# Start-up of the first feed-forward block: input load queue, order of norm work, and placement of the constant and parameter loads

A Trainium2 kernel in Tile, reviewed for correctness before it was run.

## The reference

~~~python
import jax, jax.numpy as jnp
from jax import lax
import numpy as np
D_MODEL = 1024
BATCH = 1
SEQ = 256
DEPTH = 2
D_MIX = D_MODEL
HEAD_DIM = 64
N_FOX_HEADS = 4
N_GMLP_GROUPS = 4
N_NSA_HEADS = 4
N_NSA_KV = 1
N_POOL_GROUPS = 4
W_FOX = N_FOX_HEADS * HEAD_DIM
W_GMLP = N_GMLP_GROUPS * HEAD_DIM
W_NSA = N_NSA_HEADS * HEAD_DIM
W_POOL = N_POOL_GROUPS * HEAD_DIM
W_NSA_KV = N_NSA_KV * HEAD_DIM
IN_SPLITS = (W_FOX, W_FOX, W_FOX, N_FOX_HEADS, W_GMLP, W_GMLP, W_NSA, W_NSA_KV, W_NSA_KV, W_NSA_KV, W_NSA_KV, W_NSA_KV, W_NSA_KV, 3 * N_NSA_HEADS, W_POOL)
N_IN = 3 * W_FOX + N_FOX_HEADS + 2 * W_GMLP + W_NSA + 6 * W_NSA_KV + 3 * N_NSA_HEADS + W_POOL
D_FF = 2816
ROPE_THETA = 500000.0
ROPE_DIM = HEAD_DIM // 4
Q_BLOCK = 128
NSA_Q_BLOCK = 64
GMLP_CHUNK = 128
CMP_LEN = 32
CMP_STRIDE = 16
CMP_HIDDEN = 256
SEL_LEN = 64
SEL_TOP = 16
WINDOW = 512
POOL_SIZES = (2, 4, 8, 16)
FFN_RES_WEIGHT = 0.5
EPS = 1e-6
NEG_INF = -1e30
SEL_FORCE = 1e3
kernel_name = 'hybrid_fox_gmlp_nsa_pool_macaron'
F32 = jnp.float32
def rms_norm(x, g):
    xf = x.astype(F32)
    y = xf * lax.rsqrt(jnp.mean(xf * xf, axis=-1, keepdims=True) + EPS)
    return (y * g.astype(F32)).astype(x.dtype)
def swiglu_ffn(x, g, w1, w3, w2):
    h = rms_norm(x, g)
    return (jax.nn.silu(h @ w1) * (h @ w3)) @ w2
def rope_partial(x, pos):
    half = ROPE_DIM // 2
    inv = ROPE_THETA ** (-jnp.arange(half, dtype=F32) * 2.0 / ROPE_DIM)
    ang = pos.astype(F32)[:, None] * inv[None, :]
    cos = jnp.cos(ang)[:, None, :].astype(x.dtype)
    sin = jnp.sin(ang)[:, None, :].astype(x.dtype)
    x1 = x[..., :half]
    x2 = x[..., half:ROPE_DIM]
    return jnp.concatenate([x1 * cos - x2 * sin, x2 * cos + x1 * sin, x[..., ROPE_DIM:]], axis=-1)
def split_mixing_columns(p):
    offs = []
    acc = 0
    for s in IN_SPLITS[:-1]:
        acc += s
        offs.append(acc)
    return jnp.split(p, offs, axis=-1)
def fox_mixer(q, k, v, f_logit, f_bias, g_q, g_k):
    B, T, H, Dh = q.shape
    q = rms_norm(q, g_q)
    k = rms_norm(k, g_k)
    log_f = jax.nn.log_sigmoid((f_logit + f_bias).astype(F32))
    c = jnp.cumsum(log_f, axis=1).transpose(0, 2, 1)
    scale = Dh ** -0.5
    kpos = jnp.arange(T)
    def block(i):
        t0 = i * Q_BLOCK
        q_i = lax.dynamic_slice_in_dim(q, t0, Q_BLOCK, axis=1)
        c_i = lax.dynamic_slice_in_dim(c, t0, Q_BLOCK, axis=2)
        s = jnp.einsum('bqhd,bshd->bhqs', q_i, k).astype(F32) * scale
        s = s + c_i[..., :, None] - c[:, :, None, :]
        qpos = t0 + jnp.arange(Q_BLOCK)
        s = jnp.where(kpos[None, :] <= qpos[:, None], s, NEG_INF)
        p = jax.nn.softmax(s, axis=-1).astype(v.dtype)
        return jnp.einsum('bhqs,bshd->bqhd', p, v)
    o = lax.map(block, jnp.arange(T // Q_BLOCK))
    return o.transpose(1, 0, 2, 3, 4).reshape(B, T, H * Dh)
def gmlp_mixer(u, v, g_v, w_s, b_s):
    B, T, W = u.shape
    G = N_GMLP_GROUPS
    Dg = W // G
    C = GMLP_CHUNK
    u = jax.nn.gelu(u)
    v = rms_norm(jax.nn.gelu(v).reshape(B, T, G, Dg), g_v.reshape(G, Dg))
    vc = v.reshape(B, T // C, C, G, Dg)
    w = w_s * jnp.tril(jnp.ones((C, C), w_s.dtype))
    s = jnp.einsum('gts,bcsgd->bctgd', w, vc) + b_s.T[:, :, None]
    return u * s.reshape(B, T, W)
def compress_kv(kv, pos_emb, w1, w2):
    B, T, Hk, Dh = kv.shape
    nc = (T - CMP_LEN) // CMP_STRIDE + 1
    idx = jnp.arange(nc)[:, None] * CMP_STRIDE + jnp.arange(CMP_LEN)[None, :]
    blocks = kv[:, idx] + pos_emb[None, None, :, None, :]
    flat = blocks.transpose(0, 1, 3, 2, 4).reshape(B, nc, Hk, CMP_LEN * Dh)
    return jax.nn.gelu(flat @ w1) @ w2
def cmp_to_sel_overlap(nc, nsel):
    cs = np.arange(nc) * CMP_STRIDE
    ce = cs + CMP_LEN
    ss = np.arange(nsel) * SEL_LEN
    se = ss + SEL_LEN
    ov = np.clip(np.minimum(ce[:, None], se[None, :]) - np.maximum(cs[:, None], ss[None, :]), 0, None)
    return jnp.asarray(ov / CMP_LEN, dtype=F32)
def nsa_mixer(q, kc, vc, ks, vs, kw, vw, gate_logit, gate_b, g_q, g_kc, g_ks, g_kw,
              pos_k, k_w1, k_w2, pos_v, v_w1, v_w2):
    B, T = q.shape[:2]
    H, Hk, Dh = N_NSA_HEADS, N_NSA_KV, HEAD_DIM
    Hg = H // Hk
    Qb = NSA_Q_BLOCK
    scale = Dh ** -0.5
    pos = jnp.arange(T)
    q = rope_partial(rms_norm(q.reshape(B, T, H, Dh), g_q), pos).reshape(B, T, Hk, Hg, Dh)
    kc, vc, ks, vs, kw, vw = [a.reshape(B, T, Hk, Dh) for a in (kc, vc, ks, vs, kw, vw)]
    nc = (T - CMP_LEN) // CMP_STRIDE + 1
    cmp_end = jnp.arange(nc) * CMP_STRIDE + CMP_LEN - 1
    k_cmp = rope_partial(rms_norm(compress_kv(kc, pos_k, k_w1, k_w2), g_kc), cmp_end)
    v_cmp = compress_kv(vc, pos_v, v_w1, v_w2)
    s = jnp.einsum('btghd,bngd->bghtn', q, k_cmp).astype(F32) * scale
    m_cmp = cmp_end[None, :] <= pos[:, None]
    p_cmp = jnp.where(m_cmp, jax.nn.softmax(jnp.where(m_cmp, s, NEG_INF), axis=-1), 0.0)
    o_cmp = jnp.einsum('bghtn,bngd->btghd', p_cmp.astype(v_cmp.dtype), v_cmp)
    nsel = T // SEL_LEN
    n_top = min(SEL_TOP, nsel)
    imp = jnp.einsum('bghtn,nj->bgtj', p_cmp, cmp_to_sel_overlap(nc, nsel))
    blk = jnp.arange(nsel)[None, :]
    cur = (pos // SEL_LEN)[:, None]
    forced = ((blk == 0) | (blk == cur) | (blk == cur - 1)).astype(F32)
    imp = jnp.where(blk <= cur, imp + SEL_FORCE * forced, NEG_INF)
    top_val, top_idx = lax.top_k(imp, n_top)
    top_ok = top_val > NEG_INF * 0.5
    ks = rope_partial(rms_norm(ks, g_ks), pos)
    ks_blocks = ks.reshape(B, nsel, SEL_LEN, Hk, Dh).transpose(0, 3, 1, 2, 4)
    vs_blocks = vs.reshape(B, nsel, SEL_LEN, Hk, Dh).transpose(0, 3, 1, 2, 4)
    kw_pad = jnp.pad(rope_partial(rms_norm(kw, g_kw), pos), ((0, 0), (WINDOW, 0), (0, 0), (0, 0)))
    vw_pad = jnp.pad(vw, ((0, 0), (WINDOW, 0), (0, 0), (0, 0)))
    bi = jnp.arange(B)[:, None, None, None]
    gi = jnp.arange(Hk)[None, :, None, None]
    m_len = n_top * SEL_LEN
    def block(i):
        t0 = i * Qb
        q_i = lax.dynamic_slice_in_dim(q, t0, Qb, axis=1)
        t_i = t0 + jnp.arange(Qb)
        idx = lax.dynamic_slice_in_dim(top_idx, t0, Qb, axis=2)
        ok = lax.dynamic_slice_in_dim(top_ok, t0, Qb, axis=2)
        k_g = ks_blocks[bi, gi, idx].reshape(B, Hk, Qb, m_len, Dh)
        v_g = vs_blocks[bi, gi, idx].reshape(B, Hk, Qb, m_len, Dh)
        kpos = (idx[..., None] * SEL_LEN + jnp.arange(SEL_LEN)).reshape(B, Hk, Qb, m_len)
        m_s = jnp.repeat(ok, SEL_LEN, axis=-1) & (kpos <= t_i[None, None, :, None])
        s = jnp.einsum('bqghd,bgqmd->bghqm', q_i, k_g).astype(F32) * scale
        p = jax.nn.softmax(jnp.where(m_s[:, :, None], s, NEG_INF), axis=-1)
        o_s = jnp.einsum('bghqm,bgqmd->bqghd', p.astype(v_g.dtype), v_g)
        kw_i = lax.dynamic_slice_in_dim(kw_pad, t0, WINDOW + Qb, axis=1)
        vw_i = lax.dynamic_slice_in_dim(vw_pad, t0, WINDOW + Qb, axis=1)
        wpos = t0 - WINDOW + jnp.arange(WINDOW + Qb)
        d = t_i[:, None] - wpos[None, :]
        m_w = (d >= 0) & (d < WINDOW) & (wpos[None, :] >= 0)
        s = jnp.einsum('bqghd,bsgd->bghqs', q_i, kw_i).astype(F32) * scale
        p = jax.nn.softmax(jnp.where(m_w, s, NEG_INF), axis=-1)
        o_w = jnp.einsum('bghqs,bsgd->bqghd', p.astype(vw_i.dtype), vw_i)
        return o_s, o_w
    o_s, o_w = lax.map(block, jnp.arange(T // Qb))
    o_s = o_s.transpose(1, 0, 2, 3, 4, 5).reshape(B, T, Hk, Hg, Dh)
    o_w = o_w.transpose(1, 0, 2, 3, 4, 5).reshape(B, T, Hk, Hg, Dh)
    g = jax.nn.sigmoid((gate_logit + gate_b).astype(F32)).astype(q.dtype).reshape(B, T, Hk, Hg, 3)
    o = g[..., 0:1] * o_cmp + g[..., 1:2] * o_s + g[..., 2:3] * o_w
    return o.reshape(B, T, H * Dh)
def pool_mixer(z, w_p, scale):
    B, T, W = z.shape
    G = N_POOL_GROUPS
    Dg = W // G
    zf = z.astype(F32)
    cs = jnp.cumsum(zf, axis=1)
    cs = jnp.concatenate([jnp.zeros_like(cs[:, :1]), cs], axis=1)
    win = jnp.repeat(jnp.array(POOL_SIZES, jnp.int32), Dg)
    t = jnp.arange(T)[:, None]
    lo = jnp.maximum(t + 1 - win[None, :], 0)
    lo_sum = jnp.take_along_axis(cs, jnp.broadcast_to(lo[None], (B, T, W)), axis=1)
    cnt = jnp.minimum(t + 1, win[None, :]).astype(F32)
    pooled = ((cs[:, 1:] - lo_sum) / cnt - zf).astype(z.dtype).reshape(B, T, G, Dg)
    y = jnp.einsum('btgd,gde->btge', pooled, w_p)
    return y.reshape(B, T, W) * scale
def setup_inputs(seed: int = 0) -> dict:
    key = jax.random.key(seed)
    ks = list(jax.random.split(key, 40))
    L = DEPTH
    def nrm(shape, scale):
        return jax.random.normal(ks.pop(), shape, F32) * scale
    def gain(shape):
        return 1.0 + 0.02 * jax.random.normal(ks.pop(), shape, F32)
    return {
        'x': nrm((BATCH, SEQ, D_MODEL), 1.0),
        'ffn1_norm': gain((L, D_MODEL)),
        'ffn1_w1': nrm((L, D_MODEL, D_FF), D_MODEL ** -0.5),
        'ffn1_w3': nrm((L, D_MODEL, D_FF), D_MODEL ** -0.5),
        'ffn1_w2': nrm((L, D_FF, D_MODEL), D_FF ** -0.5),
        'mix_norm': gain((L, D_MODEL)),
        'w_in': nrm((L, D_MODEL, N_IN), D_MODEL ** -0.5),
        'w_out': nrm((L, D_MIX, D_MODEL), D_MIX ** -0.5),
        'fox_f_bias': jax.random.uniform(ks.pop(), (L, N_FOX_HEADS), F32, 1.0, 4.0),
        'fox_q_norm': gain((L, HEAD_DIM)),
        'fox_k_norm': gain((L, HEAD_DIM)),
        'gmlp_v_norm': gain((L, W_GMLP)),
        'gmlp_w_s': nrm((L, N_GMLP_GROUPS, GMLP_CHUNK, GMLP_CHUNK), GMLP_CHUNK ** -0.5),
        'gmlp_b_s': gain((L, N_GMLP_GROUPS, GMLP_CHUNK)),
        'nsa_q_norm': gain((L, HEAD_DIM)),
        'nsa_kc_norm': gain((L, HEAD_DIM)),
        'nsa_ks_norm': gain((L, HEAD_DIM)),
        'nsa_kw_norm': gain((L, HEAD_DIM)),
        'nsa_cmp_pos_k': nrm((L, CMP_LEN, HEAD_DIM), 0.1),
        'nsa_cmp_k_w1': nrm((L, CMP_LEN * HEAD_DIM, CMP_HIDDEN), (CMP_LEN * HEAD_DIM) ** -0.5),
        'nsa_cmp_k_w2': nrm((L, CMP_HIDDEN, HEAD_DIM), CMP_HIDDEN ** -0.5),
        'nsa_cmp_pos_v': nrm((L, CMP_LEN, HEAD_DIM), 0.1),
        'nsa_cmp_v_w1': nrm((L, CMP_LEN * HEAD_DIM, CMP_HIDDEN), (CMP_LEN * HEAD_DIM) ** -0.5),
        'nsa_cmp_v_w2': nrm((L, CMP_HIDDEN, HEAD_DIM), CMP_HIDDEN ** -0.5),
        'nsa_gate_bias': nrm((L, 3 * N_NSA_HEADS), 0.02),
        'pool_w': nrm((L, N_POOL_GROUPS, W_POOL // N_POOL_GROUPS, W_POOL // N_POOL_GROUPS), (W_POOL // N_POOL_GROUPS) ** -0.5),
        'pool_scale': gain((L, W_POOL)),
        'ffn2_norm': gain((L, D_MODEL)),
        'ffn2_w1': nrm((L, D_MODEL, D_FF), D_MODEL ** -0.5),
        'ffn2_w3': nrm((L, D_MODEL, D_FF), D_MODEL ** -0.5),
        'ffn2_w2': nrm((L, D_FF, D_MODEL), D_FF ** -0.5),
    }
def reference(x, ffn1_norm, ffn1_w1, ffn1_w3, ffn1_w2, mix_norm, w_in, w_out,
              fox_f_bias, fox_q_norm, fox_k_norm, gmlp_v_norm, gmlp_w_s, gmlp_b_s,
              nsa_q_norm, nsa_kc_norm, nsa_ks_norm, nsa_kw_norm,
              nsa_cmp_pos_k, nsa_cmp_k_w1, nsa_cmp_k_w2, nsa_cmp_pos_v, nsa_cmp_v_w1, nsa_cmp_v_w2,
              nsa_gate_bias, pool_w, pool_scale, ffn2_norm, ffn2_w1, ffn2_w3, ffn2_w2):
    B, T, _ = x.shape
    for l in range(DEPTH):
        x = x + FFN_RES_WEIGHT * swiglu_ffn(x, ffn1_norm[l], ffn1_w1[l], ffn1_w3[l], ffn1_w2[l])
        h = rms_norm(x, mix_norm[l])
        (fq, fk, fv, ff, gu, gv, nq, nkc, nvc, nks, nvs, nkw, nvw, ng, pz) = split_mixing_columns(h @ w_in[l])
        fshape = (B, T, N_FOX_HEADS, HEAD_DIM)
        o_a = fox_mixer(fq.reshape(fshape), fk.reshape(fshape), fv.reshape(fshape), ff,
                        fox_f_bias[l], fox_q_norm[l], fox_k_norm[l])
        o_b = gmlp_mixer(gu, gv, gmlp_v_norm[l], gmlp_w_s[l], gmlp_b_s[l])
        o_c = nsa_mixer(nq, nkc, nvc, nks, nvs, nkw, nvw, ng, nsa_gate_bias[l],
                        nsa_q_norm[l], nsa_kc_norm[l], nsa_ks_norm[l], nsa_kw_norm[l],
                        nsa_cmp_pos_k[l], nsa_cmp_k_w1[l], nsa_cmp_k_w2[l],
                        nsa_cmp_pos_v[l], nsa_cmp_v_w1[l], nsa_cmp_v_w2[l])
        o_d = pool_mixer(pz, pool_w[l], pool_scale[l])
        x = x + jnp.concatenate([o_a, o_b, o_c, o_d], axis=-1) @ w_out[l]
        x = x + FFN_RES_WEIGHT * swiglu_ffn(x, ffn2_norm[l], ffn2_w1[l], ffn2_w3[l], ffn2_w2[l])
    return x
_first_inputs = setup_inputs
def setup_inputs(seed=0):
    import zlib
    import numpy as np
    out = dict(_first_inputs(seed))
    spreads = {}
    factors = {'ffn1_norm': 4.836,
     'mix_norm': 3.369,
     'fox_q_norm': 8.0,
     'fox_k_norm': 8.0,
     'gmlp_v_norm': 8.0,
     'gmlp_b_s': 7.553,
     'nsa_q_norm': 8.0,
     'nsa_kc_norm': 8.0,
     'nsa_ks_norm': 8.0,
     'nsa_kw_norm': 8.0,
     'nsa_cmp_pos_k': 8.0,
     'nsa_cmp_pos_v': 3.397,
     'nsa_gate_bias': 8.0,
     'pool_scale': 5.659,
     'ffn2_norm': 6.221}
    for name, (base, spread) in spreads.items():
        noise = np.random.default_rng([zlib.crc32(name.encode()), seed]).standard_normal(out[name].shape)
        drawn = base * np.exp(spread * noise) if base else spread * noise
        out[name] = __import__('jax').numpy.asarray(drawn.astype(out[name].dtype))
    for name, factor in factors.items():
        out[name] = (out[name] * factor).astype(out[name].dtype)
    return out
_narrow_inputs = setup_inputs
def setup_inputs(seed=0):
    out = dict(_narrow_inputs(seed))
    wider = {'gmlp_v_norm': 4.0,
     'gmlp_b_s': 3.02,
     'nsa_kc_norm': 12.0,
     'nsa_ks_norm': 3.89,
     'nsa_kw_norm': 4.22,
     'nsa_cmp_pos_v': 7.01,
     'nsa_gate_bias': 12.0,
     'pool_scale': 3.02}
    for name, times in wider.items():
        mean = out[name].mean()
        out[name] = (mean + times * (out[name] - mean)).astype(out[name].dtype)
    return out
_drawn_inputs = setup_inputs
def setup_inputs(seed=0):
    import zlib
    import numpy as np
    out = dict(_drawn_inputs(seed))
    spreads = {}
    factors = {}
    for name, (base, spread) in spreads.items():
        noise = np.random.default_rng([zlib.crc32(name.encode()), seed]).standard_normal(out[name].shape)
        drawn = base * np.exp(spread * noise) if base else spread * noise
        out[name] = __import__('jax').numpy.asarray(drawn.astype(out[name].dtype))
    for name, factor in factors.items():
        out[name] = (out[name] * factor).astype(out[name].dtype)
    return out
~~~

## The kernel before

This version passed the check below.

Parts that the change does not touch are left out, as marked.

~~~python
from types import SimpleNamespace
import numpy as np
import concourse.bass as bass
import concourse.tile as tile
from concourse import mybir
from concourse._compat import with_exitstack
F32 = mybir.dt.float32
F32R = mybir.dt.float32r
AF = mybir.ActivationFunctionType
ALU = mybir.AluOpType
AX = mybir.AxisListType
PSUM = bass.MemoryType.PSUM
L = 2
T = 256
D = 1024
DFF = 2816
NM = DFF // 128
EPS = 1e-6
NEG = -1e30
NC = 15
NTILES = 35
_COLS = {}
_o = 0
for _n, _w in (("fq", 256), ("fk", 256), ("fv", 256), ("ff", 4), ("gu", 256), ("gv", 256), ("nq", 256),
               ("kc", 64), ("vc", 64), ("ks", 64), ("vs", 64), ("kw", 64), ("vw", 64), ("ng", 12), ("pz", 256)):
    _COLS[_n] = (_o, _w)
    _o += _w
NIN = _o
_GROUPS = {"A": ("kc", "vc", "gv"), "B": ("nq", "ks", "kw"), "D": ("fv", "vs", "vw", "ff", "ng"), "C": ("fq", "fk")}
_GW = {g: sum(_COLS[n][1] for n in ns) for g, ns in _GROUPS.items()}
_KORD = (2, 3, 6, 7, 4, 5, 0, 1)
def _offsets(items):
    at, o = {}, 0
    for n, w in items:
        at[n] = (o, w)
        o += w
    return at, o
_PAR, _NPAR = _offsets((("mix_g", 8), ("ffn2_g", 8), ("fgq", 1), ("fgk", 1), ("ngain", 384),
                        ("gvn", 256), ("bs", 256), ("bias16", 16), ("pos", 32), ("pscale", 2), ("kcn", 64),
                        ("cw2", 256), ("wsT", 512), ("pw", 256)))
_CON, _NCON = _offsets((("mask", 256),
                        ("rope", 64), ("crope", 32), ("cmask", 32), ("crow", 2), ("eighth", 14),
                        ("band", 1088), ("stack", 16)))
@with_exitstack
def tile_macaron(ctx, tc, xT, g0, const0, consts, params, w13, w2, wA, wB, wD, wC, wE, wcmp, wo, out):
    nc = tc.nc
    def pool(name, bufs, **kw):
        return ctx.enter_context(tc.tile_pool(name=name, bufs=bufs, **kw))
    const = pool("const", 1)
    raws = pool("raw", 3)
    spl = pool("spl", 4)
    wk = pool("wk", 2)
    at = pool("at", 6)
    w1p = pool("w1p", 1)
    tiles = pool("tiles", NTILES)
    banks = pool("banks", 8, space=PSUM)
    def bank_a():
        a = banks.tile([128, 512], F32, name="a", tag="bank")
        return a
    def bank_h():
        h = banks.tile([128, 512], F32, name="h", tag="bank")
        return h
    def s2():
        s = tiles.tile([128, 512], F32, name="s", tag="tile")
        return s
    def halves(s):
        return s.rearrange("p (a n) -> p a n", a=2)
    def split(src, n, cuts=4, loads=1):
        h = spl.tile([128, 2048], F32R)
        lo = spl.tile([128, 2048], F32R)
        r = raws.tile([128, 2048], F32)
        def part(a, b):
            nc.sync.dma_start(r[:, a:b], src[:, a:b])
            for i in range(a, b, n // cuts):
                c = slice(i, min(i + n // cuts, b))
                nc.scalar.activation(h[:, c], r[:, c], AF.Copy)
                nc.vector.tensor_tensor(lo[:, c], r[:, c], h[:, c].bitcast(F32), op=ALU.subtract)
        for i in range(loads):
            part(n * i // loads, n * (i + 1) // loads)
        return (h[:, :n], lo[:, :n]) if loads else (h[:, :n], lo[:, :n], part)
    def split_scaled(src, scale, n=T):
        hl = tiles.tile([128, 2 * n], F32R, name="hl", tag="tile")
        th, tl = hl[:, :n], hl[:, n:]
        if scale is None:
            nc.scalar.activation(th, src, AF.Copy)
            nc.vector.tensor_tensor(tl, src, th.bitcast(F32), op=ALU.subtract)
        else:
            nc.scalar.activation(th, src, AF.Copy, scale=scale)
            nc.vector.scalar_tensor_tensor(tl, src, scale, th.bitcast(F32), op0=ALU.mult, op1=ALU.subtract)
        return th, tl, hl
    def mm3(o, wgt, mov, start, stop):
        nc.tensor.matmul(o, wgt[0], mov[0], start=start, stop=False)
        nc.tensor.matmul(o, wgt[0], mov[1], start=False, stop=False)
        return nc.tensor.matmul(o, wgt[1], mov[0], start=False, stop=stop)
    def mm2(o, wgt, mov, start, stop):
        nc.tensor.matmul(o, wgt[0], mov[2], start=start, stop=False)
        return nc.tensor.matmul(o[:, :T], wgt[1], mov[0], start=False, stop=stop)
    nc.scalar.preload_act_table_set("silu_and_others")
    idle = s2()[:, 0:256]
    nc.vector.memset(idle, 0.0)
    hot = bank_h()
    for _ in range(5):
        nc.tensor.matmul(hot[:, :256], idle[:, :128], idle, start=True, stop=True)
    g0t = const.tile([128, 8 * L], F32)
    x = const.tile([128, 8, T], F32)
    c0t = const.tile([128, 384], F32)
    cst = const.tile([128, _NCON], F32)
    ident, tri1 = c0t[:, 0:128], c0t[:, 128:384]
    tri, ones = tri1[:, 0:128], tri1[:, 128:256]
    def C(name, p=128):
        o, w = _CON[name]
        return cst[0:p, o:o + w]
    mhalf = const.tile([128, 16], F32)
    nc.vector.memset(mhalf, -0.5)
    mask = C("mask")
    nkz = const.tile([128, 2, 2, 256], F32)
    fkz = const.tile([128, 2, 2, 256], F32)
    kcz = const.tile([128, 2, 16], F32)
    vbd = const.tile([128, 2, 128], F32)
    pcm = const.tile([128, 8, 32], F32)
    for tl0 in (nkz, fkz, kcz, vbd, pcm):
        nc.gpsimd.memset(tl0, 0.0)
    rope = C("rope").rearrange("p (a t c) -> p a t c", a=2, t=2)
    def inv_rms(ss, n, width, p=128):
        ms = wk.tile([128, 16], F32)
        nc.gpsimd.tensor_scalar(ms[:p, :width], ss, 1.0 / n, EPS, op0=ALU.mult, op1=ALU.add)
        iv = wk.tile([128, 16], F32)
        nc.gpsimd.tensor_tensor(iv[:p, :width], ms[:p, :width], mhalf[:p, :width], op=ALU.pow)
        return iv[:p, :width]
    class Norm:
        def __init__(self, gain, on_pool=False):
            self.gain, self.xs, self.sq, self.on_pool = gain, [], [], on_pool
        def chunk(self, k):
            self.xs.append(split_scaled(x[:, k, :], self.gain[:, k:k + 1]))
            if k % 2:
                j = s2()
                xk = x[:, k - 1:k + 1, :].rearrange("p a n -> p (a n)")
                if self.on_pool:
                    nc.gpsimd.tensor_tensor(j, xk, xk, op=ALU.mult)
                else:
                    nc.scalar.activation(j, xk, AF.Square)
                self.sq.append(j)
            if k % 4 == 3:
                b, a = self.sq.pop(), self.sq.pop()
                nc.gpsimd.tensor_tensor(a, a, b, op=ALU.add)
                self.sq.append(a)
        def rstd(self):
            a, b = self.sq
            nc.gpsimd.tensor_tensor(a, a, b, op=ALU.add)
            nc.gpsimd.tensor_tensor(a[:, 0:T], a[:, 0:T], a[:, T:2 * T], op=ALU.add)
            p = bank_h()
            for t in range(2):
                nc.tensor.matmul(p[:, t:t + 1], a[:, 128 * t:128 * t + 128], ones[:, 0:1], start=True, stop=True)
            ms = wk.tile([128, 2], F32)
            nc.vector.tensor_scalar(ms, p[:, 0:2], 1.0 / D, EPS, op0=ALU.mult, op1=ALU.add)
            rs = wk.tile([128, 2], F32)
            nc.gpsimd.tensor_tensor(rs, ms, mhalf[:, 0:2], op=ALU.pow)
            return rs
    def finish(k, accs, factor, norm):
        for acc in accs:
            nc.vector.scalar_tensor_tensor(x[:, k, :], acc, factor, x[:, k, :], op0=ALU.mult, op1=ALU.add)
        if norm is not None:
            norm.chunk(k)
        else:
            nc.sync.dma_start(out[:, k, :], x[:, k, :])
    def bcast_rows(rstd):
        p = bank_h()
        for t in range(2):
            nc.tensor.transpose(p[:, 128 * t:128 * t + 128], rstd[:, t:t + 1].to_broadcast([128, 128]), ident)
        rb = wk.tile([128, T], F32)
        nc.vector.tensor_copy(rb, p[:, :T])
        return rb
    def ffn(l, f, norm, gain, at_step):
        first = norm is None
        if first:
            norm = Norm(g0t, True)
        w13s, hid, w2s, st = {}, {}, {}, {}
        def up_products(m, k):
            h, lo = w13s[m]
            for j in range(2):
                c = slice(256 * k + 128 * j, 256 * k + 128 * j + 128)
                ins = mm2(st[m][j], (h[:, c], lo[:, c]), norm.xs[k], k == 0, k == 7)
            return ins
        def up_first():
            parts = []
            for m in range(2):
                st[m] = [bank_h(), bank_h()]
                h, lo, part = split(w13[l, f, m], 2048, loads=0)
                w13s[m] = h, lo
                parts.append(part)
            for a, b in ((0, 1), (1, 2), (2, 4), (4, 6), (6, 8)):
                nc.sync.dma_start(x[:, a:b, :], xT[:, a:b, :])
                if a == 0:
                    nc.sync.dma_start(g0t, g0)
                for k in range(a, b):
                    norm.chunk(k)
                for part in parts:
                    part(256 * a, 256 * b)
                for k in range(a, b):
                    for m in range(2):
                        up_products(m, k)
            for fn in at_step.get(1, ()):
                fn()
        def up(m, mid=None):
            w13s[m] = split(w13[l, f, m], 2048, cuts=4 if m < 3 else 2, loads=2 if first and m == 2 else 1)
            for fn in at_step.get(m, ()):
                fn()
            st[m] = [bank_h(), bank_h()]
            for k in range(8):
                ins = up_products(m, k)
                if k == (1 if first else 3) and mid is not None:
                    with tc.issue_after(ins.ins):
                        mid()
        def act(m):
            hr = halves(s2())
            for j in range(2):
                nc.scalar.activation(hr[:, j, :], st[m][j][:, T:], AF.Copy)
                nc.vector.tensor_tensor(hr[:, j, :], st[m][j][:, :T], hr[:, j, :], op=ALU.add)
            nc.vector.tensor_tensor(hr, hr, st["rb"].unsqueeze(1).to_broadcast([128, 2, T]), op=ALU.mult)
            gt = hr[:, 0, :]
            nc.scalar.activation(gt, gt, AF.Silu)
            nc.vector.tensor_tensor(gt, gt, hr[:, 1, :], op=ALU.mult)
            hid[m] = split_scaled(gt, None)
        def w2_slot(i):
            w2s[i] = split(w2[l, f, i], 2048, cuts=2)
        def down(c):
            acc = bank_a()
            for m in range(NM):
                i, o = divmod(NM * c + m, 16)
                if i not in w2s:
                    w2_slot(i)
                s = slice(128 * o, 128 * o + 128)
                mm2(acc, (w2s[i][0][:, s], w2s[i][1][:, s]), hid[m], m == 0, m == NM - 1)
            return halves(acc)
        def rows():
            st["rb"] = bcast_rows(st["rstd"])
            act(0)
            act(1)
        for m in range(NM):
            if not (first and m < 2):
                up(m, rows if m == 2 else None)
            elif m == 0:
                up_first()
            if m == 1:
                st["rstd"] = norm.rstd()
            if m > 1:
                act(m)
        nxt = None if gain is None else Norm(gain)
        for c in range(8):
            acc = down(c)
            finish(c, (acc[:, 0, :], acc[:, 1, :]), 0.5, nxt)
        return nxt
    def mixer(l, norm, par):
        def Pm(name, p=128):
            o, w = _PAR[name]
            return par[0:p, o:o + w]
        xs = norm.xs
        oT = {}
        e = SimpleNamespace()
        def scales():
            e.rstd = norm.rstd()
            rs8 = wk.tile([128, 2, 14], F32)
            for t in range(2):
                nc.gpsimd.tensor_scalar(rs8[:, t, :], C("eighth"), e.rstd[:, t:t + 1], None, op0=ALU.mult)
            e.rs8 = rs8
        def project(wg, n):
            ps = [bank_a(), bank_a()]
            for q in range(2):
                h, lo = split(wg[q], 4 * n)
                for kk in range(4):
                    k = 4 * q + kk
                    s = slice(n * kk, n * kk + n)
                    for t in range(2):
                        tok = slice(128 * t, 128 * t + 128)
                        mm3(ps[t][:, :n], (xs[k][0][:, tok], xs[k][1][:, tok]), (h[:, s], lo[:, s]), k == 0, k == 7)
            return ps
        def head_scales(ps, nh, width, col):
            hs = wk.tile([128, 2, 8], F32)
            for t in range(2):
                sq = s2()
                nc.scalar.activation(sq[:, :width], ps[t][:, :width], AF.Square, scale=e.rstd[:, t:t + 1])
                nc.vector.tensor_reduce(hs[:, t, :nh], sq[:, :width].rearrange("p (h d) -> p h d", d=64),
                                        op=ALU.add, axis=AX.X)
            hi = wk.tile([128, 2, 8], F32)
            nc.gpsimd.tensor_scalar(hi[:, :, :nh], hs[:, :, :nh], 1.0 / 64, EPS, op0=ALU.mult, op1=ALU.add)
            hr = wk.tile([128, 2, 8], F32, name="hrt")
            nc.gpsimd.tensor_tensor(hr[:, :, :nh], hi[:, :, :nh],
                                    mhalf.rearrange("p (a b) -> p a b", a=2)[:, :, :nh], op=ALU.pow)
            ht = wk.tile([128, 2, 8], F32)
            nc.gpsimd.tensor_tensor(ht[:, :, :nh], hr[:, :, :nh], e.rs8[:, :, col:col + nh], op=ALU.mult)
            return ht
        def head_norm(ps, ht, nh, width):
            nt = [s2(), s2()]
            for t in range(2):
                nc.vector.tensor_tensor(nt[t][:, :width].rearrange("p (h d) -> p h d", d=64),
                                        ps[t][:, :width].rearrange("p (h d) -> p h d", d=64),
                                        ht[:, t, :nh].unsqueeze(2).to_broadcast([128, nh, 64]), op=ALU.mult)
            return nt
        def transposed(blocks):
            p = bank_h()
            for i, b in enumerate(blocks):
                nc.tensor.transpose(p[:, 128 * i:128 * i + 128], b, ident)
            return halves(p)
        def a_proj():
            e.pA = project(wA[l], 384)
        def a_evac():
            kcv = halves(s2())
            gv = halves(s2())
            for t in range(2):
                nc.scalar.activation(kcv[:, t, 0:128], e.pA[t][:, 0:128], AF.Copy, scale=e.rstd[:, t:t + 1])
                nc.vector.tensor_scalar(kcv[:, t, 128:192], e.pA[t][:, 0:64], e.rstd[:, t:t + 1], None, op0=ALU.mult)
                nc.scalar.activation(gv[:, t, :], e.pA[t][:, 128:384], AF.Gelu_apprx_tanh, scale=e.rstd[:, t:t + 1])
            e.kcv, e.gv = kcv, gv
        def cmp_windows():
# ... lines 315 to 317 left out
            bhl = [tiles.tile([128, 512], F32R, name="bhl", tag="tile")[:, 0:32 * NC].rearrange("p (s n) -> p s n", s=16)
# ... lines 319 to 331 left out
        def cmp_hidden(a):
            p = bank_h()
            for q in range(2):
                h, lo = split(wcmp[l, a, q], 2048)
                for s in range(8):
                    cs = slice(256 * s, 256 * s + 256)
                    nc.tensor.matmul(p[0:2 * NC, 0:256], e.bhl[a][:, 8 * q + s, :], h[:, cs],
                                     start=q == 0 and s == 0, stop=False)
                    nc.tensor.matmul(p[0:NC, 0:256], e.bhl[a][:, 8 * q + s, 0:NC], lo[:, cs],
                                     start=False, stop=q == 1 and s == 7)
            hid = wk.tile([32, 256], F32)
            nc.vector.tensor_copy(hid[0:2 * NC, :], p[0:2 * NC, 0:256])
            return hid
        def cmp_gelu(a, hid):
            p = bank_h().rearrange("p (h n) -> p h n", h=2)
            for hb in range(2):
                nc.tensor.matmul(p[:, hb, 0:NC], hid[0:2 * NC, 128 * hb:128 * hb + 128], C("stack", 2 * NC)[:, 0:NC],
                                 start=True, stop=True)
            if a == 0:
                ch = w1p.tile([128, 2, 16], F32)
                nc.scalar.activation(ch[:, :, 0:NC], p[:, :, 0:NC], AF.Gelu_apprx_tanh)
                e.ch = ch
            else:
                chv = w1p.tile([128, 2, 4, 32], F32)
                nc.gpsimd.memset(chv, 0.0)
                for hb in range(2):
                    e.gelu = nc.scalar.activation(chv[:, hb, :, 0:NC], p[:, hb, 0:NC].unsqueeze(1).to_broadcast([128, 4, NC]),
                                         AF.Gelu_apprx_tanh)
                e.chv = chv
        def cmp_out():
# ... lines 362 to 372 left out
            kss = wk.tile([128, 1], F32)
            kcn = w1p.tile([16, 128], F32)
            nc.scalar.activation(kcn[0:NC, 64:128], pkc[0:NC, 0:64], AF.Square, accum_out=kss[0:NC, :])
            kiv = inv_rms(kss[0:NC, :], 64, 1, NC)
            nc.vector.scalar_tensor_tensor(kcn[0:NC, 0:64], pkc[0:NC, 0:64], kiv, Pm("kcn", NC), op0=ALU.mult,
                                           op1=ALU.mult)
            cr = C("crope", NC).rearrange("p (a c) -> p a c", a=2)
            ct = w1p.tile([16, 32], F32)
# ... lines 381 to 392 left out
        def u_proj():
            h, lo = split(wE[l, 0], 2048)
            pu = halves(bank_h())
            for c in range(2):
                for k in range(8):
                    s = slice(256 * k + 128 * c, 256 * k + 128 * c + 128)
                    mm3(pu[:, c, :], (h[:, s], lo[:, s]), xs[k], k == 0, k == 7)
            e.pu = pu
        def u_evac():
# ... lines 402 to 406 left out
        def gate_norm():
            gsq = halves(s2())
            nc.scalar.activation(gsq, e.gv, AF.Square)
            gss = wk.tile([128, 8], F32)
            nc.vector.tensor_reduce(gss, gsq.rearrange("p t (g d) -> p (t g) d", d=64), op=ALU.add, axis=AX.X)
# ... lines 412 to 421 left out
        def gate_mix():
            pg = halves(bank_h())
            for g in range(4):
                rows = slice(64 * (g % 2), 64 * (g % 2) + 64)
                for t in range(2):
                    nc.tensor.matmul(pg[rows, g // 2, 128 * t:128 * t + 128], e.gvn[:, t, 64 * g:64 * g + 64],
                                     e.wsT[:, g, :], start=True, stop=True)
            go = halves(s2())
            bs = Pm("bs").rearrange("p (c n) -> p c n", c=2)
# ... lines 431 to 437 left out
        def z_proj():
            h, lo = split(wE[l, 1], 2048)
            pz = halves(bank_h())
            for t in range(2):
                tok = slice(128 * t, 128 * t + 128)
                for k in range(8):
                    s = slice(256 * k, 256 * k + 256)
                    mm3(pz[:, t, :], (xs[k][0][:, tok], xs[k][1][:, tok]), (h[:, s], lo[:, s]), k == 0, k == 7)
            z = halves(s2())
            for t in range(2):
                nc.scalar.activation(z[:, t, :], pz[:, t, :], AF.Copy, scale=e.rstd[:, t:t + 1])
            e.z = z
        def pool_mix():
            band = C("band").rearrange("p (g n) -> p g n", g=4)
            pp = halves(bank_h())
            for g in range(4):
                o = pp[64 * (g % 2):64 * (g % 2) + 64, g // 2, :]
                zg = slice(64 * g, 64 * g + 64)
                nc.tensor.matmul(o[:, 0:128], e.z[:, 0, zg], band[:, g, 0:128], start=True, stop=False)
                nc.tensor.matmul(o[:, 128:256], e.z[:, 1, zg], band[:, g, 128:256], start=False, stop=False)
                nc.tensor.matmul(o[:, 128:144], e.z[:, 0, zg], band[:, g, 256:272], start=False, stop=True)
            po = halves(s2())
            nc.scalar.activation(po, pp, AF.Copy)
            e.po = po
        def pool_out():
            pw = Pm("pw").rearrange("p (c e) -> p c e", c=2)
            py = halves(bank_h())
            for c in range(2):
                nc.tensor.matmul(py[:, c, :], pw[:, c, :], e.po[:, c, :], start=True, stop=True)
            for c in range(2):
                oT[6 + c] = split_scaled(py[:, c, :], Pm("pscale")[:, c:c + 1])
# ... lines 469 to 472 left out
        def b_post():
            nt = head_norm(e.pB, e.hB, 6, 384)
            nqk = w1p.tile([128, 2, 448], F32)
# ... lines 476 to 478 left out
            ra = w1p.tile([128, 2, 6, 16], F32)
            rc = w1p.tile([128, 2, 6, 16], F32)
# ... lines 481 to 488 left out
        def keys(dst, p, scale):
            for par2 in range(2):
                rows = slice(64 * par2, 64 * par2 + 64)
                nc.scalar.activation(dst[rows, :, par2, :], p[rows], AF.Copy,
                                     scale=1.0 if scale is None else scale[rows])
        def b_heads():
            nqT = halves(s2())
# ... lines 496 to 502 left out
        def d_post():
            v = [s2(), s2()]
            gl = w1p.tile([128, 2, 16], F32)
# ... lines 506 to 510 left out
        def gates():
            gate = w1p.tile([128, 2, 12], F32)
# ... lines 513 to 519 left out
            lf = w1p.tile([128, 2, 4], F32)
# ... lines 521 to 525 left out
        def forget_sums():
            pc = bank_h()
            nc.tensor.matmul(pc[:, 0:4], tri, e.lf[:, 0, :], start=True, stop=True)
            nc.tensor.matmul(pc[:, 4:8], ones, e.lf[:, 0, :], start=True, stop=False)
            nc.tensor.matmul(pc[:, 4:8], tri, e.lf[:, 1, :], start=False, stop=True)
            cc = wk.tile([128, 2, 4], F32)
            nc.vector.tensor_copy(cc.rearrange("p t h -> p (t h)"), pc[:, 0:8])
            ncc = wk.tile([128, 2, 4], F32)
# ... lines 534 to 558 left out
        def cmp_scores():
            p = bank_h()
            for t in range(2):
                for pair in range(2):
                    o = 32 * (2 * t + pair)
                    nc.tensor.matmul(p[:, o:o + 32].rearrange("p (a n) -> p a n", a=2)[:, :, 0:NC],
                                     e.nqT[:, pair, 128 * t:128 * t + 128], kcz[:, :, 0:NC], start=True, stop=True)
            sc = w1p.tile([128, 2, 4, 16], F32)
            nc.vector.tensor_tensor(sc[:, :, :, 0:NC],
# ... lines 568 to 571 left out
            cmx = wk.tile([128, 8], F32)
# ... lines 573 to 575 left out
            csm = wk.tile([128, 8], F32)
            nc.vector.tensor_reduce(csm, sc8, op=ALU.add, axis=AX.X)
            crv = wk.tile([128, 2, 4], F32)
# ... lines 579 to 584 left out
        def cmp_weights():
# ... lines 586 to 589 left out
            pcT = w1p.tile([128, 256], F32)
            nc.scalar.activation(pcT, p[:, 0:256], AF.Copy)
            e.pcT = pcT
        def scores(jb):
            s = bank_h()
            nc.tensor.matmul(s[:, 0:128], jb.q()[:, 0:128], jb.k[:, 0:128], start=True, stop=True)
            nc.tensor.matmul(s[:, 128:384], jb.q()[:, 128:256], jb.k[:, 0:256], start=True, stop=True)
            bias = jb.bias()
            sn = s2()
            nm = at.tile([128, 2], F32)
            sm = at.tile([128, 2], F32)
# ... lines 601 to 606 left out
        def weights(jb):
            rv = at.tile([128, 2], F32)
# ... lines 609 to 619 left out
        def values(jb):
# ... lines 621 to 623 left out
            nc.tensor.matmul(e.acc[rows, 0:256], e.v[0][:, jb.v:jb.v + 64], jb.pT[:, 0:256], start=jb.branch != 2,
                             stop=False)
            nc.tensor.matmul(e.acc[rows, 128:256], e.v[1][:, jb.v:jb.v + 64], jb.pT[:, 256:384], start=False,
                             stop=jb.branch is None)
            if jb.done is not None and jb.branch is not None:
                nc.tensor.matmul(e.acc[:, 0:256], vbd[:, jb.hh // 2, :], e.pcT, start=False, stop=True)
            if jb.done is not None:
                oT[jb.done] = split_scaled(e.acc[:, 0:256], None)
        jobs = []
        for hh in range(4):
            for br in (1, 2):
                jobs.append(SimpleNamespace(
                    hh=hh, branch=br, q=lambda hh=hh: e.nqT[:, hh // 2, :], k=nkz[:, (br - 1) ^ (hh % 2), hh % 2, :],
                    bias=lambda: (mask[:, 128:256], mask), v=192 + 64 * br, first=hh % 2 == 0 and br == 1, pair=hh // 2,
                    done=4 + hh // 2 if hh % 2 and br == 2 else None))
        for hh in range(4):
            jobs.append(SimpleNamespace(
                hh=hh, branch=None, q=lambda hh=hh: e.fqT[:, hh // 2, :], k=fkz[:, hh // 2, hh % 2, :],
                bias=lambda hh=hh: fox_bias(hh), v=64 * hh, first=hh % 2 == 0, pair=hh // 2, done=hh // 2 if hh % 2 else None))
        def attention(i):
            if i < len(jobs):
                scores(jobs[i])
            if 0 <= i - 2 < len(jobs):
                weights(jobs[i - 2])
            if 0 <= i - 4 < len(jobs):
                values(jobs[i - 4])
        def out_part(d, q, accs):
            h, lo = split(wo[l, d, q], 2048)
            for c in range(4):
                for kk in range(4):
                    s = slice(512 * kk + 128 * c, 512 * kk + 128 * c + 128)
                    mm3(accs[c // 2][:, c % 2, :], (h[:, s], lo[:, s]), oT[_KORD[4 * q + kk]],
                        q == 0 and kk == 0 and c % 2 == 0, q == 1 and kk == 3 and c % 2 == 1)
                    yield
        def fill(n):
            for _ in range(n):
                next(filler, None)
        a_proj()
        scales()
        a_evac()
        e.accs = [bank_a(), bank_a()]
        z_proj()
        cmp_windows()
        u_proj()
        gate_norm()
        b_proj()
        b_stats()
        u_evac()
        hk = cmp_hidden(0)
        hv = cmp_hidden(1)
        gate_mix()
        pool_mix()
        cmp_gelu(0, hk)
        cmp_gelu(1, hv)
        b_post()
        cmp_out()
        pool_out()
        cmp_keys()
        b_heads()
        d_proj()
        attention(0)
        d_post()
        attention(1)
        c_proj()
        c_stats()
        gates()
        wacc = [halves(bank_a()), halves(bank_a())]
        filler = out_part(0, 0, wacc)
        forget_sums()
        attention(2)
        attention(3)
        cmp_scores()
        attention(4)
        fill(2)
        c_post()
        cmp_weights()
        fill(2)
        attention(5)
        fill(1)
        c_heads()
        fill(2)
        attention(6)
        fill(2)
        attention(7)
        fill(1)
        attention(8)
        attention(9)
        fill(1)
        attention(10)
        fill(3)
        attention(11)
        fill(2)
        attention(12)
        attention(13)
        attention(14)
        attention(15)
        nxt = Norm(Pm("ffn2_g"))
        fill(16)
        for _ in out_part(0, 1, wacc):
            pass
        for c in range(0, 4, 2):
            for i in range(2):
                finish(c + i, (wacc[c // 2][:, i, :],), 1.0, nxt)
        wacc = [halves(bank_a()), halves(bank_a())]
        for q in range(2):
            for _ in out_part(1, q, wacc):
                pass
        for c in range(0, 4, 2):
            for i in range(2):
                finish(4 + c + i, (wacc[c // 2][:, i, :],), 1.0, nxt)
        return nxt
    norm = None
    for l in range(L):
        par = const.tile([128, _NPAR], F32, name="par")
        steps = {2: [lambda: nc.sync.dma_start(par, params[l])]}
        if l == 0:
            steps[1] = [lambda: nc.sync.dma_start(c0t, const0)]
            steps[3] = [lambda: nc.sync.dma_start(cst, consts)]
        o, w = _PAR["mix_g"]
        norm = ffn(l, 0, norm, par[:, o:o + w], steps)
        norm = mixer(l, norm, par)
        norm = ffn(l, 1, norm, None if l == L - 1 else g0t[:, 8 * l + 8:8 * l + 16], {})
def _constants():
    f = np.float32
    s, t = np.arange(128)[:, None], np.arange(128)[None, :]
    c = {}
    c["mask"] = np.concatenate([np.zeros((128, 128)), np.where(t <= s, 0.0, NEG)], 1)
    first = np.concatenate([np.eye(128), s <= t, np.ones((128, 128))], 1).astype(f)
    inv = f(500000.0) ** (-np.arange(8, dtype=f) * f(2.0) / f(16))
    def tables(pos):
        ang = (pos.astype(f)[:, None] * inv[None, :]).astype(np.float64)
        return np.concatenate([np.cos(ang)] * 2, 1), np.concatenate([-np.sin(ang), np.sin(ang)], 1)
    co, si = tables(np.arange(T))
    c["rope"] = np.stack([co.reshape(2, 128, 16), si.reshape(2, 128, 16)]).transpose(2, 0, 1, 3).reshape(128, 64)
    end = np.arange(NC) * 16 + 31
    co, si = tables(end)
    c["crope"] = np.zeros((128, 32))
    c["crope"][:NC] = np.concatenate([co, si], 1)
    tok = (np.arange(2)[None, :] * 128 + np.arange(128)[:, None])
    cm = np.where(end[None, None, :] <= tok[:, :, None], 0.0, NEG)
    c["cmask"] = np.concatenate([cm, np.zeros((128, 2, 1))], 2).reshape(128, 32)
    c["crow"] = (tok >= 31).astype(f)
    c["eighth"] = np.tile(np.array([0.125] * 4 + [1.0] * 4 + [0.125] * 4 + [1.0] * 2), (128, 1))
    band = np.zeros((128, 4, 272))
    for g, win in enumerate((2, 4, 8, 16)):
        ss, tt = np.arange(T)[:, None], np.arange(T)[None, :]
        m = ((ss <= tt) & (ss > tt - win)) / np.minimum(tt + 1, win) - (ss == tt)
        band[:, g, 0:128] = m[0:128, 0:128]
        band[:, g, 128:256] = m[128:256, 128:256]
        band[:, g, 256:272] = m[0:128, 128:144]
    c["band"] = band.reshape(128, 1088)
    c["stack"] = np.zeros((128, 16))
    c["stack"][0:NC, 0:NC] = c["stack"][NC:2 * NC, 0:NC] = np.eye(NC)
    return first, np.concatenate([np.asarray(c[n], dtype=f).reshape(128, w) for n, (_, w) in _CON.items()], 1)
def _pack(a):
    f = np.float32
    a = {k: np.asarray(v) for k, v in a.items()}
    col = lambda g: g.reshape(L, -1, 128).transpose(0, 2, 1)
    rep = lambda g: np.broadcast_to(g[:, None, :], (L, 128, g.shape[-1]))
    p = {}
    p["mix_g"], p["ffn2_g"] = col(a["mix_norm"]), col(a["ffn2_norm"])
    p["fgq"] = np.tile(a["fox_q_norm"], (1, 2))[:, :, None]
    p["fgk"] = np.tile(a["fox_k_norm"], (1, 2))[:, :, None]
    p["ngain"] = rep(np.concatenate([np.tile(a["nsa_q_norm"], (1, 4)), a["nsa_ks_norm"], a["nsa_kw_norm"]], 1))
    p["gvn"] = rep(a["gmlp_v_norm"])
    p["bs"] = np.repeat(a["gmlp_b_s"].reshape(L, 2, 2, 128), 64, axis=2).transpose(0, 2, 1, 3)
    p["bias16"] = rep(np.concatenate([a["fox_f_bias"], a["nsa_gate_bias"]], 1))
    pos = np.stack([a["nsa_cmp_pos_k"], a["nsa_cmp_pos_v"]], 1)
    p["pos"] = pos.reshape(L, 2, 16, 2, 64).transpose(0, 3, 4, 1, 2)
    p["pscale"] = col(a["pool_scale"])
    p["kcn"] = rep(a["nsa_kc_norm"])
    cw2 = np.stack([a["nsa_cmp_k_w2"], a["nsa_cmp_v_w2"]], 1)
    p["cw2"] = cw2.reshape(L, 2, 2, 128, 64).transpose(0, 3, 1, 2, 4)
    p["wsT"] = a["gmlp_w_s"].transpose(0, 3, 1, 2)
    pw = np.zeros((L, 2, 64, 2, 2, 64), f)
    for e in range(2):
        pw[:, e, :, :, e, :] = a["pool_w"][:, e::2].transpose(0, 2, 1, 3)
    p["pw"] = pw
    params = np.concatenate([np.asarray(p[n], dtype=f).reshape(L, 128, w) for n, (_, w) in _PAR.items()], 2)
    rows = lambda w: w.reshape(L, 8, 128, -1).transpose(0, 2, 1, 3)
    w13, w2 = [], []
    for i in (1, 2):
        up = np.stack([a[f"ffn{i}_w1"], a[f"ffn{i}_w3"]], 1).reshape(L, 2, 8, 128, NM, 128)
        w13.append(up.transpose(0, 4, 3, 2, 1, 5).reshape(L, NM, 128, 2048))
        down = a[f"ffn{i}_w2"].reshape(L, NM, 128, 8, 128).transpose(0, 2, 3, 1, 4)
        w2.append(down.reshape(L, 128, NM // 2, 2048).transpose(0, 2, 1, 3))
    win = {n: a["w_in"][:, :, o:o + w] for n, (o, w) in _COLS.items()}
    def group(names):
        w = rows(np.concatenate([win[n] for n in names], 2))
        return w.reshape(L, 128, 2, -1).transpose(0, 2, 1, 3)
    cw1 = np.stack([a["nsa_cmp_k_w1"], a["nsa_cmp_v_w1"]], 1).reshape(L, 2, 2, 8, 128, 256)
    wo = a["w_out"].reshape(L, 8, 128, 2, 512)[:, list(_KORD)].reshape(L, 2, 4, 128, 2, 512)
    x = a["x"][0]
    const0, consts = _constants()
    return {
        "xT": x.T.reshape(8, 128, T).transpose(1, 0, 2),
        "g0": a["ffn1_norm"].reshape(L, 8, 128).transpose(2, 0, 1).reshape(128, 16),
        "const0": const0,
        "consts": consts,
        "params": params,
        "w13": np.stack(w13, 1), "w2": np.stack(w2, 1),
        "wA": group(_GROUPS["A"]), "wB": group(_GROUPS["B"]), "wD": group(_GROUPS["D"]), "wC": group(_GROUPS["C"]),
        "wE": np.stack([rows(win["gu"]).reshape(L, 128, 2048), rows(win["pz"]).reshape(L, 128, 2048)], 1),
        "wcmp": cw1.transpose(0, 1, 2, 4, 3, 5).reshape(L, 2, 2, 128, 2048),
        "wo": wo.transpose(0, 4, 1, 3, 2, 5).reshape(L, 2, 2, 128, 2048),
    }
def kernel(**inputs):
    import concourse.bacc as bacc
    from concourse.bass_utils import run_bass_kernel_spmd
    nc = bacc.Bacc("TRN2", target_bir_lowering=False, num_devices=1)
    arrays, args = {}, []
    for name, a in _pack(inputs).items():
        a = np.ascontiguousarray(a)
        arrays[f"in_{name}_dram"] = a
        args.append(nc.dram_tensor(f"in_{name}_dram", a.shape, mybir.dt.from_np(a.dtype), kind="ExternalInput").ap())
    args.append(nc.dram_tensor("out_0_dram", (128, 8, T), F32, kind="ExternalOutput").ap())
    with tile.TileContext(nc) as tc:
        tile_macaron(tc, *args)
    r = run_bass_kernel_spmd(nc, [arrays], core_ids=[0])
    return np.ascontiguousarray(r.results[0]["out_0_dram"].transpose(2, 1, 0).reshape(1, T, D))
~~~

## The change

The change shortens the kernel's start. The first slice of `x` and the norm gains go out on the scalar queue before the activation table load. The squares for the first norm are taken off the path to the first matmuls by splitting `Norm.chunk` into `operand` and `square`, with the squares run after all up-products of the first two weight slots. The loads of `c0t`, `par` and `cst` move to later steps so that they do not compete with the first weight loads.

~~~diff
--- before.py
+++ after.py
@@ -94,16 +94,18 @@
         return nc.tensor.matmul(o, wgt[1], mov[0], start=False, stop=stop)
     def mm2(o, wgt, mov, start, stop):
         nc.tensor.matmul(o, wgt[0], mov[2], start=start, stop=False)
         return nc.tensor.matmul(o[:, :T], wgt[1], mov[0], start=False, stop=stop)
+    g0t = const.tile([128, 8 * L], F32)
+    x = const.tile([128, 8, T], F32)
+    nc.scalar.dma_start(x[:, 0:1, :], xT[:, 0:1, :])
+    nc.scalar.dma_start(g0t, g0)
     nc.scalar.preload_act_table_set("silu_and_others")
     idle = s2()[:, 0:256]
     nc.vector.memset(idle, 0.0)
     hot = bank_h()
     for _ in range(5):
         nc.tensor.matmul(hot[:, :256], idle[:, :128], idle, start=True, stop=True)
-    g0t = const.tile([128, 8 * L], F32)
-    x = const.tile([128, 8, T], F32)
     c0t = const.tile([128, 384], F32)
     cst = const.tile([128, _NCON], F32)
     ident, tri1 = c0t[:, 0:128], c0t[:, 128:384]
     tri, ones = tri1[:, 0:128], tri1[:, 128:256]
@@ -127,19 +129,19 @@
         iv = wk.tile([128, 16], F32)
         nc.gpsimd.tensor_tensor(iv[:p, :width], ms[:p, :width], mhalf[:p, :width], op=ALU.pow)
         return iv[:p, :width]
     class Norm:
-        def __init__(self, gain, on_pool=False):
-            self.gain, self.xs, self.sq, self.on_pool = gain, [], [], on_pool
+        def __init__(self, gain):
+            self.gain, self.xs, self.sq = gain, [], []
         def chunk(self, k):
+            self.operand(k)
+            self.square(k)
+        def operand(self, k):
             self.xs.append(split_scaled(x[:, k, :], self.gain[:, k:k + 1]))
+        def square(self, k):
             if k % 2:
                 j = s2()
-                xk = x[:, k - 1:k + 1, :].rearrange("p a n -> p (a n)")
-                if self.on_pool:
-                    nc.gpsimd.tensor_tensor(j, xk, xk, op=ALU.mult)
-                else:
-                    nc.scalar.activation(j, xk, AF.Square)
+                nc.scalar.activation(j, x[:, k - 1:k + 1, :].rearrange("p a n -> p (a n)"), AF.Square)
                 self.sq.append(j)
             if k % 4 == 3:
                 b, a = self.sq.pop(), self.sq.pop()
                 nc.gpsimd.tensor_tensor(a, a, b, op=ALU.add)
@@ -172,9 +174,9 @@
         return rb
     def ffn(l, f, norm, gain, at_step):
         first = norm is None
         if first:
-            norm = Norm(g0t, True)
+            norm = Norm(g0t)
         w13s, hid, w2s, st = {}, {}, {}, {}
         def up_products(m, k):
             h, lo = w13s[m]
             for j in range(2):
@@ -188,20 +190,19 @@
                 h, lo, part = split(w13[l, f, m], 2048, loads=0)
                 w13s[m] = h, lo
                 parts.append(part)
             for a, b in ((0, 1), (1, 2), (2, 4), (4, 6), (6, 8)):
-                nc.sync.dma_start(x[:, a:b, :], xT[:, a:b, :])
-                if a == 0:
-                    nc.sync.dma_start(g0t, g0)
-                for k in range(a, b):
-                    norm.chunk(k)
+                if a:
+                    nc.sync.dma_start(x[:, a:b, :], xT[:, a:b, :])
                 for part in parts:
                     part(256 * a, 256 * b)
                 for k in range(a, b):
+                    norm.operand(k)
+                for k in range(a, b):
                     for m in range(2):
                         up_products(m, k)
-            for fn in at_step.get(1, ()):
-                fn()
+            for k in range(8):
+                norm.square(k)
         def up(m, mid=None):
             w13s[m] = split(w13[l, f, m], 2048, cuts=4 if m < 3 else 2, loads=2 if first and m == 2 else 1)
             for fn in at_step.get(m, ()):
                 fn()
@@ -734,12 +735,12 @@
         return nxt
     norm = None
     for l in range(L):
         par = const.tile([128, _NPAR], F32, name="par")
-        steps = {2: [lambda: nc.sync.dma_start(par, params[l])]}
+        steps = {6: [lambda: nc.sync.dma_start(par, params[l])]}
         if l == 0:
-            steps[1] = [lambda: nc.sync.dma_start(c0t, const0)]
-            steps[3] = [lambda: nc.sync.dma_start(cst, consts)]
+            steps[2] = [lambda: nc.sync.dma_start(c0t, const0)]
+            steps[10] = [lambda: nc.sync.dma_start(cst, consts)]
         o, w = _PAR["mix_g"]
         norm = ffn(l, 0, norm, par[:, o:o + w], steps)
         norm = mixer(l, norm, par)
         norm = ffn(l, 1, norm, None if l == L - 1 else g0t[:, 8 * l + 8:8 * l + 16], {})
~~~

## The check

The check is the build for the chip, then a run in the instruction-level simulator with its race detector on. The run must end, and the outputs must be finite and agree with the reference within bounds. The ways it can end:

A. it passes
B. a data race: two accesses to the same memory (SBUF, PSUM or DRAM) that nothing orders, a PSUM bank conflict among them
C. a semaphore race: a wait that different increments can meet, or an increment or clear that is not ordered with a wait and can change what the wait sees
D. deadlock or hang: instructions wait on each other for ever, whether the build finds the cycle, the simulator stops, or the run times out
E. NaN or inf turns up in an output or on the way
F. wrong values: finite, but they differ from the reference by more than the check allows
G. a read of memory that was never written or still holds another tile's data, or an access out of bounds
H. the build refuses the kernel: no space, an operand or instruction that the hardware rules do not allow, or a check of the builder such as low-precision accumulation
I. the chip stops the program with an error

## The review, before the run

**Constant tile `c0t` (least trusted).** `ones` is a view of it: `tri1[:, 128:256]`, columns 256 to 383. Its only writer is `nc.sync.dma_start(c0t, const0)`. Before the change this was `steps[1]`, run at the end of `up_first` by `for fn in at_step.get(1, ())`. That loop is gone and the load is now `steps[2]`, run inside `up(2, ...)`.

The `m` loop for the first block goes as follows:
- m=0: `up_first()` runs and issues no step function.
- m=1: `up` is skipped because `first and m < 2`. Then `st["rstd"] = norm.rstd()` runs.
- m=2: `up(2, rows)` runs `split`, and only then the `c0t` load.

`rstd()` at m=1 emits `nc.tensor.matmul(p[:, t:t + 1], a[...], ones[:, 0:1], ...)` twice. Both read `c0t` column 256 before any instruction in program order has written the tile.

Tile derives dependencies from trace order. These reads therefore have no producer to wait for, and the later DMA becomes a write after read that must wait for them. No reordering can put the load first.

The `const` pool has one buffer per tag, and nothing else has written those bytes. A slot is given at the first write, so at the read the tile has none. The build may reject the read or find that neither side can go first. If it does run, the bytes are NaN. If nothing refuses the read, that NaN passes through `ms`, `rs`, `bcast_rows` and `rb` into every hidden tile and the output.

`ident` is safe. `bcast_rows` is called from `rows`, the `mid` hook of `up(2)`, after the step function. `tri` is used only in the mixer.

**`par` at step 6.** Its first reader is the next norm's gain, in `finish` after all 22 up steps. In layer 1 the new `par` tile takes the slot of layer 0's, whose last readers are in layer 0's mixer. Safe.

**`cst` at step 10.** `mask` and `rope` are only views when they are built. The first reads are in the mixer. Safe.

**`x` and `g0t`.** Chunk 0 and `g0t` are loaded through `nc.scalar.dma_start` ahead of every reader. The loop skips a=0 with `if a:`, and the other pieces 1, 2:4, 4:6 and 6:8 are each loaded before `norm.operand(k)`. All eight chunks are covered once. Plain copies from the scalar queue are allowed.

**Squares.** `for k in range(8): norm.square(k)` keeps the order that `k % 2` and `k % 4 == 3` need. It leaves two tiles in `sq` for `a, b = self.sq`. All of `x` is loaded by then, and nothing overwrites `x` until `finish`. ScalarE now does the Square, also in fp32. Later norms still call `chunk`, which does both halves.

**Slots and banks.** The tag `tile` has 35 slots. Start-up holds `idle`, eight operand tiles and at most four squares, so 13. The later peak of eight operands plus 22 hidden tiles and temporaries is unchanged. Up to `rstd()` at m=1, PSUM holds `hot`, four accumulators and the `rstd` bank, so at most six of eight. `raws` has 3 buffers and `spl` has 4, as before, with two weight slots open in `up_first`.

**Semaphores.** Tile generates all of them, and the change adds no manual wait or increment.

**Which failure comes first.** The fault is a read of a tile that has not yet been written. NaN in the run, a slot deadlock and a plain builder refusal are the other ways it could be reported.

Chances: A 3%, B 2%, C 1%, D 11%, E 24%, F 2%, G 48%, H 8%, I 1%.

Forecast: G.

## The result

The version read memory that it had not written, or went out of bounds.

~~~text
RuntimeError: Attempt to read data for sbuf tensor c0t_92 (id: 9) accessed memory that's uninitialized
~~~

## The repair

A later version passed the same check. Against the failing version:

~~~diff
--- before.py
+++ after.py
@@ -194,18 +194,20 @@
                 if a:
                     nc.sync.dma_start(x[:, a:b, :], xT[:, a:b, :])
                 for part in parts:
                     part(256 * a, 256 * b)
                 for k in range(a, b):
                     norm.operand(k)
                 for k in range(a, b):
                     for m in range(2):
                         up_products(m, k)
+            for fn in at_step.get(1, ()):
+                fn()
             for k in range(8):
                 norm.square(k)
         def up(m, mid=None):
             w13s[m] = split(w13[l, f, m], 2048, cuts=4 if m < 3 else 2, loads=2 if first and m == 2 else 1)
             for fn in at_step.get(m, ()):
                 fn()
             st[m] = [bank_h(), bank_h()]
             for k in range(8):
                 ins = up_products(m, k)
@@ -732,19 +734,19 @@
         for c in range(0, 4, 2):
             for i in range(2):
                 finish(4 + c + i, (wacc[c // 2][:, i, :],), 1.0, nxt)
         return nxt
     norm = None
     for l in range(L):
         par = const.tile([128, _NPAR], F32, name="par")
         steps = {6: [lambda: nc.sync.dma_start(par, params[l])]}
         if l == 0:
-            steps[2] = [lambda: nc.sync.dma_start(c0t, const0)]
+            steps[1] = [lambda: nc.sync.dma_start(c0t, const0)]
             steps[10] = [lambda: nc.sync.dma_start(cst, consts)]
         o, w = _PAR["mix_g"]
         norm = ffn(l, 0, norm, par[:, o:o + w], steps)
         norm = mixer(l, norm, par)
         norm = ffn(l, 1, norm, None if l == L - 1 else g0t[:, 8 * l + 8:8 * l + 16], {})
 def _constants():
     f = np.float32
     s, t = np.arange(128)[:, None], np.arange(128)[None, :]
     c = {}
~~~

## Which parts matter

Each of these was run through the same check:

- only the part of the repair at lines 203 to 203 (from `for k in range(8):`) of the failing version: read memory that it had not written, or went out of bounds, as before
- only the part of the repair at lines 741 to 741 (from `steps[2] = [lambda: nc.sync.dma_start(c0t, const0)]`) of the failing version: was refused by the build ("  line 841, in kernel: with tile.TileContext(nc) as tc:")

## Why

**The fault.** `c0t` is read before the only instruction that writes it has been issued. `ones` is not a tile of its own. By `ident, tri1 = c0t[:, 0:128], c0t[:, 128:384]` and `tri, ones = tri1[:, 0:128], tri1[:, 128:256]` it is columns 256 to 383 of `c0t`. The only writer is `nc.sync.dma_start(c0t, const0)`.

Two edits bear on it. One moves the load from `steps[1]` to `steps[2]`; this is enough by itself, as the run with only the loop put back shows. The other removes `for fn in at_step.get(1, ()):` from the end of `up_first`, so that a load at `steps[1]` would not be issued in the first block at all.

**Order in the first block.** Trip by trip over `for m in range(NM)`:

- m=0: `up_first()` loads the rest of `x`, makes the operands, products and squares, and runs no step function.
- m=1: `if not (first and m < 2)` skips `up(1)`, then `st["rstd"] = norm.rstd()` issues two matmuls with the operand `ones[:, 0:1]`, which is column 256 of `c0t`.
- m=2: `up(2, rows)` runs `split` and then `at_step.get(2, ())`, where the load of `c0t` first appears.

The reads precede the write in code order, so no earlier writer exists for them to wait on. The build accepts this, presumably because the tile does get a write later and so can be given a slot. The simulator then stops at a read of `c0t_92` that finds unwritten bytes. The message does not name the instruction. The two matmuls in `rstd` are the only readers of `c0t` issued before its load: `ident` is first used in `bcast_rows`, reached through `rows` inside `up(2)` after the step functions, and `tri` first in the mixer.

**The repair.** It has two parts:

- `for fn in at_step.get(1, ()): fn()` is put back in `up_first`, after the products and before the squares.
- The load is registered under `steps[1]` again.

Now the load is issued within m=0, before `rstd()` at m=1, so the matmuls have a writer to wait for. This cures the fault: column 256 holds the ones that the row sum of squares needs.

**Both parts are needed, as the runs show.**

- With the loop alone, the check failed as before. `steps` then has keys 2, 6 and 10, so `at_step.get(1, ())` is empty and the load stays at m=2.
- With `steps[1]` alone, the build refused the kernel. Nothing then calls step 1: `up(1)` is skipped in the first block, and layer 1's `steps` has only key 6. `c0t` is read but never written. As a tile gets its slot at its first write, this one would have no slot. The printed line points only at `with tile.TileContext(nc) as tc:` and gives no reason, so that explanation is an inference.

**What has nothing to do with it.** The scalar-queue loads of `x[:, 0:1, :]` and `g0t`, the split of `chunk` into `operand` and `square`, the squares on ScalarE, and `par` at step 6 and `cst` at step 10 all stand unchanged in the version that passed.

**Not settled.** The evidence does not show whether the late load of `c0t` waited for the reads or could have overtaken them. A load placed in the code just before `norm.rstd()`, outside the step table, would follow the same reasoning; not run.

## On a chip

Harm on a chip is to be expected: the two matmuls in `rstd` would multiply the squares by whatever bytes lie in column 256 of `c0t`, so `rstd`, then `rb` and every hidden tile of the first block, would be wrong unless those bytes happened to be 1.0. This rests on the code. Nothing shown states what SBUF holds before its first write, and no chip run is shown.

## The review in hindsight

The review was right in both cause and letter. The deciding step was to treat `ones` as a view of `c0t`, find its only writer, and walk the `m` loop with the `first and m < 2` branch in hand. That put `norm.rstd()` at m=1 and the load at m=2.

It kept open whether the build would object, with "The build may reject the read or find that neither side can go first." The build did neither. The load at m=2 is a first write, late but present, which is presumably why the tile could be given a slot; the fault came out at the read in the simulator, which stopped there before any NaN could spread. The run with `steps[1]` alone, where no write exists, is the one the build refused.

The parts it called safe, namely the new queue for `x` and `g0t`, the split of `chunk`, and the later `par` and `cst` loads, all remain in the version that passed.

## What to carry to other kernels

When a change delays a load, list every view cut from the loaded tile and find the first reader of each in code order; a small operand such as a column of ones is easily overlooked. When loads hang on a table of steps, check for each key that some trip really calls it, including trips that a special first case skips. A read issued ahead of the tile's only write can pass the build and fail only when it executes, so a successful build does not show that the load comes early enough.
